# A change to a kernel

A Trainium2 kernel in Tile for eight cores. Each change is traced through the code before it is run; then its result is given, and at the end why.

## The inputs

From the reference program:

~~~python
D_MODEL = 2048
BATCH = 1
SEQ = 512
DEPTH = 1
CHUNK = 64
HEAD_DIM = 128
N_HEADS_SB = 8
N_HEADS_FOX = 8
W_SB = N_HEADS_SB * HEAD_DIM
W_FOX = N_HEADS_FOX * HEAD_DIM
MIX_WIDTH = W_SB + W_FOX
IN_COLS = 3 * W_SB + 3 * W_FOX + N_HEADS_FOX
D_FF = 4 * D_MODEL
Q_BLOCK = 128
EPS = 1e-6
kernel_name = "hybrid_stickbreaking_fox_block"
_drawn_inputs = setup_float32
def setup_float32(seed: int = 0) -> dict:
    key = jax.random.key(0)
    ks = jax.random.split(key, 12)
    f32 = jnp.float32
    x = jax.random.normal(ks[0], (BATCH, SEQ, D_MODEL), f32)
    g_attn = 1.0 + 0.05 * jax.random.normal(ks[1], (DEPTH, D_MODEL), f32)
    w_in = jax.random.normal(ks[2], (DEPTH, D_MODEL, IN_COLS), f32) * D_MODEL ** -0.5
    b_f = jax.random.uniform(ks[3], (DEPTH, N_HEADS_FOX), f32, 1.0, 4.0)
    g_out_sb = 1.0 + 0.05 * jax.random.normal(ks[4], (DEPTH, W_SB), f32)
    g_out_fox = 1.0 + 0.05 * jax.random.normal(ks[5], (DEPTH, W_FOX), f32)
    w_out = jax.random.normal(ks[6], (DEPTH, MIX_WIDTH, D_MODEL), f32) * MIX_WIDTH ** -0.5
    g_mlp = 1.0 + 0.05 * jax.random.normal(ks[7], (DEPTH, D_MODEL), f32)
    w_up = jax.random.normal(ks[8], (DEPTH, D_MODEL, D_FF), f32) * D_MODEL ** -0.5
    w_down = jax.random.normal(ks[9], (DEPTH, D_FF, D_MODEL), f32) * D_FF ** -0.5
    g_final = 1.0 + 0.05 * jax.random.normal(ks[10], (D_MODEL,), f32)
    return {"x": x, "g_attn": g_attn, "w_in": w_in, "b_f": b_f,
            "g_out_sb": g_out_sb, "g_out_fox": g_out_fox, "w_out": w_out,
            "g_mlp": g_mlp, "w_up": w_up, "w_down": w_down, "g_final": g_final}
def setup_float32(seed=0):
    import zlib
    import numpy as np
    out = dict(_drawn_inputs(seed))
    spreads = {}
    factors = {}
    for name, (base, spread) in spreads.items():
        noise = np.random.default_rng([zlib.crc32(name.encode()), seed]).standard_normal(out[name].shape)
        drawn = base * np.exp(spread * noise) if base else spread * noise
        out[name] = __import__('jax').numpy.asarray(drawn.astype(out[name].dtype))
    for name, factor in factors.items():
        out[name] = (out[name] * factor).astype(out[name].dtype)
    return out
def setup_inputs():
    return {k: jnp.asarray(v).astype(jnp.bfloat16) for k, v in setup_float32(0).items()}
~~~

## The kernel

This version passes the check below.

~~~python
import numpy as np
from concourse import mybir, bass
BF = mybir.dt.bfloat16
F32 = mybir.dt.float32
ACT = mybir.ActivationFunctionType
OP = mybir.AluOpType
AX = mybir.AxisListType
EPS = 1e-6
SCALE = 128 ** -0.5
BIG = -1.0e30
def input_shard_spec():
    a = ("core_a", "core_b", "hbm")
    return {"w_up": (None, None, a), "w_down": (None, a, None)}
def kernel(tc, ins, outs):
    nc = tc.nc
    x, w_in, w_out = ins["x"], ins["w_in"], ins["w_out"]
    w_up, w_down = ins["w_up"], ins["w_down"]
    out = outs[0]
    G8 = [list(range(8))]
    sp_pid = nc.sync.partition_id()
    tab = np.zeros((128, 16), np.float32)
    for p in range(128):
        tab[p, p % 16] = 1.0
    tab_d = nc.inline_tensor(tab)
    from contextlib import ExitStack
    es = ExitStack()
    with es:
        cp = es.enter_context(tc.sbuf_pool(name="cp", bufs=1))
        wp = es.enter_context(tc.sbuf_pool(name="wp", bufs=1))
        rp = es.enter_context(tc.sbuf_pool(name="rp", bufs=1))
        sp = es.enter_context(tc.sbuf_pool(name="sp", bufs=2))
        pp = es.enter_context(tc.psum_pool(name="pp", bufs=1))
        def ps(shape, dt=F32):
            return pp.tile(shape, dt, tag="mm", name="mm", bufs=2)
        def pz(shape, dt=F32):
            return pp.tile(shape, dt, tag="pz", name="pz", bufs=4)
        def pt_(shape, dt=F32):
            return pp.tile(shape, dt, tag="pt", name="pt", bufs=2)
        nc.scalar.preload_act_table_set("natural_log_exp_and_others")
        es.enter_context(tc.manual_schedule(engines={mybir.EngineType.PE,mybir.EngineType.DVE,mybir.EngineType.Activation}))
        early = tc.sbuf_pool(name="early", bufs=1)
        ep = early.__enter__()
        xt = []
        for i in range(4):
            xt.append(ep.tile([128, 2048], BF, name=f"x{i}"))
        def load_x(i):
            nc.sync.dma_start(out=xt[i][:], in_=x[0, i * 128:(i + 1) * 128, :])
        def load_w(dst, col, n=128):
            nc.sync.dma_start(
                out=dst,
                in_=w_in[0, :, bass.ds(sp_pid * n + col, n)].rearrange("(k p) c -> p k c", p=128))
        wq_s = ep.tile([128, 16, 128], BF, name="wq_s")
        wk_s = ep.tile([128, 16, 128], BF, name="wk_s")
        wq_f = ep.tile([128, 16, 128], BF, name="wq_f")
        wk_f = ep.tile([128, 16, 128], BF, name="wk_f")
        wvf = ep.tile([128, 16, 129], BF, name="wvf")
        wvs = ep.tile([128, 16, 128], BF, name="wvs")
        load_x(0)
        grow = cp.tile([50, 128], BF, name="grow")
        nc.sync.dma_start(out=grow[0:16, :], in_=ins["g_attn"][0].rearrange("(k p) -> k p", p=128))
        load_x(1)
        load_w(wq_f[:], 3072)
        load_x(2)
        load_x(3)
        load_w(wk_f[:], 4096)
        nc.sync.dma_start(out=grow[16:32, :], in_=ins["g_mlp"][0].rearrange("(k p) -> k p", p=128))
        nc.sync.dma_start(out=grow[32:33, :], in_=ins["g_out_sb"][0:1, bass.ds(sp_pid * 128, 128)])
        nc.sync.dma_start(out=grow[33:34, :], in_=ins["g_out_fox"][0:1, bass.ds(sp_pid * 128, 128)])
        nc.sync.dma_start(out=grow[34:50, :], in_=ins["g_final"][:].rearrange("(k p) -> k p", p=128))
        bfr = cp.tile([128, 1], BF, name="bfr")
        nc.sync.dma_start(out=bfr[:], in_=ins["b_f"][0, bass.ds(sp_pid, 1)].partition_broadcast(128))
        load_w(wvf[:, :, 0:128], 5120)
        load_w(wvf[:, :, 128:129], 6144, 1)
        load_w(wq_s[:], 0)
        load_w(wk_s[:], 1024)
        load_w(wvs[:], 2048)
        tabs = cp.tile([128, 16], F32, name="tabs")
        nc.sync.dma_start(out=tabs[:], in_=tab_d[:])
        wo = wp.tile([128, 2, 2048], BF, name="wo")
        nc.sync.dma_start(out=wo[:, 0, :], in_=w_out[0, bass.ds(sp_pid * 128, 128), :])
        nc.sync.dma_start(out=wo[:, 1, :], in_=w_out[0, bass.ds(sp_pid * 128 + 1024, 128), :])
        xr = cp.tile([64, 2048], BF, name="xr")
        for b in range(4):
            nc.sync.dma_start(out=xr[b * 16:(b + 1) * 16, :], in_=x[0, bass.ds(sp_pid * 16 + b * 128, 16), :])
        wu = []
        for c in range(4):
            t = wp.tile([128, 16, 256], BF, name=f"wu{c}")
            nc.sync.dma_start(out=t[:], in_=w_up[0, :, c * 256:(c + 1) * 256].rearrange("(k p) c -> p k c", p=128))
            wu.append(t)
        wz = cp.tile([128, 512], BF, name="wz")
        nc.vector.memset(wz[:], 0.0)
        g = nc.gpsimd
        ones = cp.tile([128, 128], BF, name="ones")
        g.memset(ones[:], 1.0)
        ident = cp.tile([128, 128], BF, name="ident")
        g.affine_select(out=ident[:], in_=ones[:], pattern=[[-1, 128]], compare_op=OP.is_equal,
                        fill=0.0, base=0, channel_multiplier=1)
        onesf = cp.tile([128, 128], F32, name="onesf")
        g.memset(onesf[:], 1.0)
        identf = cp.tile([128, 128], F32, name="identf")
        g.affine_select(out=identf[:], in_=onesf[:], pattern=[[-1, 128]], compare_op=OP.is_equal,
                        fill=0.0, base=0, channel_multiplier=1)
        epsb = cp.tile([128, 1], F32, name="epsb")
        g.memset(epsb[:], EPS)
        zer = cp.tile([128, 512], BF, name="zer")
        g.memset(zer[:], 0.0)
        nones = cp.tile([128, 128], BF, name="nones")
        g.memset(nones[:], -1.0)
        ntx = cp.tile([128, 128], BF, name="ntx")
        g.affine_select(out=ntx[:], in_=nones[:], pattern=[[1, 128]], compare_op=OP.is_ge,
                        fill=0.0, base=0, channel_multiplier=-1)
        mq = cp.tile([128, 128], BF, name="mq")
        g.affine_select(out=mq[:], in_=zer[:, 0:128], pattern=[[-1, 128]], compare_op=OP.is_ge,
                        fill=BIG, base=0, channel_multiplier=1)
        negm = cp.tile([128, 2, 256], BF, name="negm")
        g.affine_select(out=negm[:], in_=zer[:].rearrange("p (a b) -> p a b", a=2), pattern=[[-128, 2], [1, 256]],
                        compare_op=OP.is_gt, fill=BIG, base=0, channel_multiplier=-1)
        ntri = cp.tile([128, 128], BF, name="ntri")
        g.affine_select(out=ntri[:], in_=nones[:], pattern=[[-1, 128]], compare_op=OP.is_ge,
                        fill=0.0, base=0, channel_multiplier=1)
        bf32 = cp.tile([128, 1], F32, name="bf32")
        g.tensor_copy(bf32[:], bfr[:])
        esel = cp.tile([128, 16], BF, name="esel")
        g.tensor_copy(esel[:], tabs[:])
        def warm(n, w=512):
            if n:
                p = pt_([128, 512])
                for _ in range(n):
                    nc.tensor.matmul(p[:, 0:w], lhsT=wz[:, 0:128], rhs=wz[:, 0:w], start=True, stop=True)
        warm(7)
        gT = cp.tile([128, 16], F32, name="gT")
        gp = pt_([128, 64], BF)
        nc.tensor.transpose(gp[:, 0:16], grow[0:16, :], ident[0:16, 0:16])
        nc.vector.tensor_copy(gT[:], gp[:, 0:16])
        hT = [ep.tile([128, 16, 256], BF, name=f"hT{h}") for h in range(2)]
        def rstd_of(ss, n):
            lnv = sp.tile([128, 1], F32, tag="lnv", name="lnv", bufs=4)
            nc.scalar.activation(lnv[:], ss, ACT.Ln, bias=epsb[:], scale=1.0 / n)
            r = sp.tile([128, 1], F32, tag="rstd", name="rstd", bufs=4)
            nc.scalar.activation(r[:], lnv[:], ACT.Exp, scale=-0.5)
            return r
        rr = [None] * 4
        rb = cp.tile([128, 512], F32, name="rb")
        rbs = cp.tile([128, 512], F32, name="rbs")
        dgt = [None] * 4
        def norm_block(i):
            h, b = i // 2, i % 2
            for kq in range(2):
                tp = pz([128, 8, 128], BF)
                for k in range(8):
                    kk = kq * 8 + k
                    nc.tensor.transpose(tp[:, k, :], xt[i][:, kk * 128:(kk + 1) * 128], ident[:])
                if i == 1 and kq == 1:
                    for k in range(8):
                        nc.scalar.activation(hT[h][:, 8 + k, 128:256], tp[:, k, :], ACT.Copy, scale=gT[:, 8 + k:9 + k])
                else:
                    nc.vector.tensor_tensor(
                        out=hT[h][:, kq * 8:(kq + 1) * 8, b * 128:(b + 1) * 128], in0=tp[:],
                        in1=gT[:, kq * 8:(kq + 1) * 8].unsqueeze(2).to_broadcast([128, 8, 128]), op=OP.mult)
                yield
        def norm_sq(i):
            junk = sp.tile([128, 2048], BF, tag="part", name="part", bufs=2)
            ss = sp.tile([128, 1], F32, tag="ss", name="ss", bufs=4)
            nc.scalar.activation(junk[:], xt[i][:], ACT.Square, accum_out=ss[:])
            lnv = sp.tile([128, 1], F32, tag="lnv", name="lnv", bufs=4)
            nc.scalar.activation(lnv[:], ss[:], ACT.Ln, bias=epsb[:], scale=1.0 / 2048)
            r = cp.tile([128, 1], F32, name=f"rr{i}")
            nc.scalar.activation(r[:], lnv[:], ACT.Exp, scale=-0.5)
            rr[i] = r
        def norm_diag(i):
            dgt[i] = sp.tile([128, 128], F32, tag="dg", name="dg")
            nc.vector.tensor_scalar(out=dgt[i][:], in0=identf[:], scalar1=rr[i][:], scalar2=None, op0=OP.mult)
        def norm_bcast(h):
            p = pt_([128, 2, 128])
            for b in range(2):
                nc.tensor.matmul(p[:, b, :], lhsT=onesf[:], rhs=dgt[2 * h + b][:], start=(b == 0), stop=True,
                                 skip_group_check=True)
            w = slice(h * 256, (h + 1) * 256)
            nc.vector.tensor_copy(rb[:, w], p[:].rearrange("p a b -> p (a b)"))
            nc.vector.tensor_scalar(out=rbs[:, w], in0=rb[:, w], scalar1=SCALE, scalar2=None, op0=OP.mult)
        gT2 = cp.tile([128, 34], F32, name="gT2")
        def gains2():
            gp2 = pt_([128, 64], BF)
            nc.tensor.transpose(gp2[:, 0:50], grow[:, :], ident[0:50, 0:50])
            nc.vector.tensor_copy(gT2[:], gp2[:, 16:50])
        qs = cp.tile([128, 512], BF, name="qs")
        ks = cp.tile([128, 512], BF, name="ks")
        qf = cp.tile([128, 512], BF, name="qf")
        kf = cp.tile([128, 512], BF, name="kf")
        vs = [cp.tile([128, 128], BF, name=f"vs{i}") for i in range(4)]
        vf = [cp.tile([128, 128], BF, name=f"vf{i}") for i in range(4)]
        fl = [cp.tile([128, 2], F32, name=f"fl{h}") for h in range(2)]
        def qkv_t(dst, w, h, sc, pre=None):
            p = ps([128, 256])
            for k in range(16):
                nc.tensor.matmul(p[:], lhsT=w[:, k, :], rhs=hT[h][:, k, :], start=(k == 0), stop=(k == 15))
            if pre is not None:
                pre()
            nc.vector.tensor_tensor(out=dst[:, h * 256:(h + 1) * 256], in0=p[:],
                                    in1=(rbs if sc else rb)[:, h * 256:(h + 1) * 256], op=OP.mult)
        def qkv_v(i, fox_side):
            h, b = i // 2, i % 2
            n = 129 if fox_side else 128
            w = wvf if fox_side else wvs
            p = ps([128, n])
            for k in range(16):
                nc.tensor.matmul(p[:], lhsT=hT[h][:, k, b * 128:(b + 1) * 128], rhs=w[:, k, :],
                                 start=(k == 0), stop=(k == 15))
            if fox_side:
                nc.vector.tensor_scalar(out=fl[h][:, b:b + 1], in0=p[:, 128:129], scalar1=rr[i][:], scalar2=bf32[:],
                                        op0=OP.mult, op1=OP.add)
                nc.scalar.activation(vf[i][:], p[:, 0:128], ACT.Copy, scale=rr[i][:])
            else:
                nc.vector.tensor_scalar(out=vs[i][:], in0=p[:], scalar1=rr[i][:], scalar2=None, op0=OP.mult)
        lfs = []
        dgh = cp.tile([128, 4, 128], BF, name="dgh")
        dgl = cp.tile([128, 4, 128], BF, name="dgl")
        def gates(h):
            ab = sp.tile([128, 2], F32, tag="g_ab", name="g_ab")
            nc.scalar.activation(ab[:], fl[h][:], ACT.Abs)
            e = sp.tile([128, 2], F32, tag="g_e", name="g_e")
            nc.scalar.activation(e[:], ab[:], ACT.Exp, scale=-1.0)
            l = sp.tile([128, 2], F32, tag="g_l", name="g_l")
            nc.scalar.activation(l[:], e[:], ACT.Ln, bias=1.0)
            yield
            lf = sp.tile([128, 2], F32, tag="g_lf", name="g_lf")
            nc.vector.scalar_tensor_tensor(out=lf[:], in0=fl[h][:], scalar=0.0, in1=l[:], op0=OP.min, op1=OP.subtract)
            hib = cp.tile([128, 2], BF, name=f"lfh{h}")
            nc.vector.tensor_copy(hib[:], lf[:])
            lob = cp.tile([128, 2], BF, name=f"lfl{h}")
            nc.vector.tensor_tensor(out=lob[:], in0=lf[:], in1=hib[:], op=OP.subtract)
            lfs.append((hib, lob))
            yield
            cps = pt_([128, 2])
            for b in range(2):
                i = 2 * h + b
                for j in range(i + 1):
                    for t in range(2):
                        nc.tensor.matmul(cps[:, b:b + 1], lhsT=(ntx if j == i else nones)[:],
                                         rhs=lfs[j // 2][t][:, j % 2:j % 2 + 1], start=(b == 0 and j == 0 and t == 0),
                                         stop=True, skip_group_check=True)
            cs = sp.tile([128, 2], F32, tag="g_c", name="g_c")
            nc.vector.tensor_copy(cs[:], cps[:])
            chi = sp.tile([128, 2], BF, tag="g_chi", name="g_chi")
            nc.vector.tensor_copy(chi[:], cs[:])
            clo = sp.tile([128, 2], F32, tag="g_clo", name="g_clo")
            nc.vector.tensor_tensor(out=clo[:], in0=cs[:], in1=chi[:], op=OP.subtract)
            for b in range(2):
                i = 2 * h + b
                nc.vector.tensor_scalar(out=dgh[:, i, :], in0=ident[:], scalar1=cs[:, b:b + 1], scalar2=None, op0=OP.mult)
                nc.vector.tensor_scalar(out=dgl[:, i, :], in0=ident[:], scalar1=clo[:, b:b + 1], scalar2=None, op0=OP.mult)
        mixT = cp.tile([128, 4, 2, 128], BF, name="mixT")
        def head_out(h, head, o, rs):
            ss = sp.tile([128, 2], F32, tag="hss", name="hss", bufs=3)
            for b in range(2):
                junk = sp.tile([128, 128], BF, tag="hj", name="hj")
                nc.scalar.activation(junk[:], o[:, b, :], ACT.Square, accum_out=ss[:, b:b + 1],
                                     **({} if rs is None else {"scale": rs[:, b:b + 1]}))
            lnv = sp.tile([128, 2], F32, tag="hln", name="hln", bufs=3)
            nc.scalar.activation(lnv[:], ss[:], ACT.Ln, bias=epsb[:], scale=1.0 / 128)
            r = sp.tile([128, 2], F32, tag="hr", name="hr", bufs=3)
            nc.scalar.activation(r[:], lnv[:], ACT.Exp, scale=-0.5)
            yield
            on = sp.tile([128, 2, 128], BF, tag="on", name="on", bufs=3)
            for b in range(2):
                if rs is None:
                    nc.vector.tensor_scalar(out=on[:, b, :], in0=o[:, b, :], scalar1=r[:, b:b + 1], scalar2=None,
                                            op0=OP.mult)
                else:
                    nc.vector.tensor_scalar(out=on[:, b, :], in0=o[:, b, :], scalar1=r[:, b:b + 1],
                                            scalar2=rs[:, b:b + 1], op0=OP.mult, op1=OP.mult)
            yield
            tp = pt_([128, 2, 128], BF)
            for b in range(2):
                nc.tensor.transpose(tp[:, b, :], on[:, b, :], ident[:])
            nc.vector.tensor_scalar(out=mixT[:, 2 * h:2 * h + 2, head, :], in0=tp[:],
                                    scalar1=gT2[:, 16 + head:17 + head], scalar2=None, op0=OP.mult)
        def sb(h):
            n2 = h + 1
            q = qs[:, h * 256:(h + 1) * 256]
            zp, hi, lo, abt = {}, {}, {}, {}
            for jp in reversed(range(n2)):
                z = pz([128, 2, 256])
                for jj in range(2):
                    j = 2 * jp + jj
                    nc.tensor.matmul(z[:, jj, :], lhsT=ks[:, j * 128:(j + 1) * 128], rhs=q, start=(jj == 0), stop=True,
                                     skip_group_check=True)
                if jp == h:
                    nc.tensor.matmul(z[:], lhsT=ident[:], rhs=negm[:], start=False, stop=True, skip_group_check=True)
                zp[jp] = z
            def chain(jp):
                ab = sp.tile([128, 2, 256], F32, tag="ab", name="ab")
                nc.scalar.activation(ab[:], zp[jp][:], ACT.Abs)
                nc.scalar.activation(ab[:], ab[:], ACT.Exp, scale=-1.0)
                nc.scalar.activation(ab[:], ab[:], ACT.Ln, bias=1.0)
                abt[jp] = ab
            def split(jp):
                s = sp.tile([128, 2, 256], F32, tag="spl", name="spl")
                nc.vector.scalar_tensor_tensor(out=s[:], in0=zp[jp][:], scalar=0.0, in1=abt[jp][:], op0=OP.max, op1=OP.add)
                th = sp.tile([128, 2, 256], BF, tag="sphi", name="sphi", bufs=3)
                nc.vector.tensor_copy(th[:], s[:])
                tl = sp.tile([128, 2, 256], BF, tag="splo", name="splo", bufs=3)
                nc.vector.tensor_tensor(out=tl[:], in0=s[:], in1=th[:], op=OP.subtract)
                hi[jp] = th
                lo[jp] = tl
            chain(h)
            yield
            if h:
                chain(0)
            yield
            split(h)
            yield
            if h:
                split(0)
            yield
            aT = {}
            for jp in reversed(range(n2)):
                z = zp[jp]
                for jj in range(2):
                    j = 2 * jp + jj
                    seq = [(jq, t) for jq in range(j, 2 * n2) for t in ((hi, lo) if jq == j else (hi,))]
                    for jq, t in seq:
                        nc.tensor.matmul(z[:, jj, :], lhsT=(ntri[:] if jq == j else nones[:]),
                                         rhs=t[jq // 2][:, jq % 2, :], start=False, stop=True,
                                         skip_group_check=True)
                a = sp.tile([128, 2, 256], BF, tag="aT", name="aT", bufs=3)
                nc.scalar.activation(a[:], z[:], ACT.Exp)
                aT[jp] = a
                if jp:
                    yield
            yield
            o = pt_([128, 2, 128])
            for b in range(2):
                i = 2 * h + b
                for j in range(i + 1):
                    nc.tensor.matmul(o[:, b, :], lhsT=aT[j // 2][:, j % 2, b * 128:(b + 1) * 128], rhs=vs[j][:],
                                     start=(b == 0 and j == 0), stop=True, skip_group_check=True)
            yield from head_out(h, 0, o, None)
        def fox(h):
            nm = sp.tile([128, 2], F32, tag="nm", name="nm")
            p = sp.tile([128, 2, 512], BF, tag="pf", name="pf")
            s = sp.tile([128, 2], F32, tag="psm", name="psm")
            zs = []
            z = None
            for b in range(2):
                i = 2 * h + b
                nk = (i + 1) * 128
                if b == 0 or h:
                    z = pz([128, 512])
                    off = 0
                else:
                    off = 128
                first = off == 0
                zz = z[:, off:off + nk]
                nc.tensor.matmul(zz, lhsT=qf[:, i * 128:(i + 1) * 128], rhs=kf[:, 0:nk], start=first, stop=True,
                                 skip_group_check=True)
                for d in (dgh, dgl):
                    nc.tensor.matmul(zz, lhsT=ones[:], rhs=d[:, 0:i + 1, :], start=False, stop=True,
                                     skip_group_check=True)
                nc.tensor.matmul(zz[:, i * 128:nk], lhsT=ident[:], rhs=mq[:], start=False, stop=True,
                                 skip_group_check=True)
                zs.append(zz)
            for b in range(2):
                nc.vector.tensor_reduce(out=nm[:, b:b + 1], in_=zs[b], axis=AX.X, op=OP.max, negate=True)
            for b in range(2):
                nk = (2 * h + b + 1) * 128
                nc.scalar.activation(p[:, b, 0:nk], zs[b], ACT.Exp, bias=nm[:, b:b + 1], accum_out=s[:, b:b + 1])
            yield
            n = 4 * h + 3
            tp = pt_([128, n, 128], BF)
            idx = [(b, j) for b in range(2) for j in range(2 * h + b + 1)]
            for m, (b, j) in enumerate(idx):
                nc.tensor.transpose(tp[:, m, :], p[:, b, j * 128:(j + 1) * 128], ident[:])
            pT = sp.tile([128, 7, 128], BF, tag="pT", name="pT")
            nc.vector.tensor_copy(pT[:, 0:n, :], tp[:])
            rs = sp.tile([128, 2], F32, tag="prs", name="prs")
            nc.vector.reciprocal(rs[:], s[:])
            yield
            o = pt_([128, 2, 128])
            for m, (b, j) in enumerate(idx):
                nc.tensor.matmul(o[:, b, :], lhsT=pT[:, m, :], rhs=vf[j][:], start=(m == 0), stop=True,
                                 skip_group_check=True)
            yield from head_out(h, 1, o, rs)
        def fin_gen(gn):
            for _ in gn:
                pass
        rcv = [rp.tile([128, 2048], BF, name=f"rcv{b}") for b in range(4)]
        hh = [rp.tile([128, 2, 8, 16, 16], BF, name=f"hh{h}") for h in range(2)]
        wT = [cp.tile([128, 16, 16], F32, name=f"wT{b}") for b in range(4)]
        ev2 = [cp.tile([128, 16], F32, name=f"ev2_{b}") for b in range(4)]
        def a2a(cc, sem, dst, src):
            inc = cc.remote_dma_broadcast_einops(dst[:], src[:], remote_sem=sem, rearrange="R (S t) f -> S (R t) f")
            cc.wait_inc(sem, inc, acquire=[dst[:]])
        def evac4(pt, banks):
            for c in range(4):
                if c % 2 == 0:
                    nc.scalar.activation(pt[:, c * 512:(c + 1) * 512], banks[c][:], ACT.Copy)
                else:
                    nc.vector.tensor_copy(pt[:, c * 512:(c + 1) * 512], banks[c][:])
        def outproj(cc, i):
            banks = []
            for c in range(4):
                p = (ps, pz)[c % 2]([128, 512])
                for hd in range(2):
                    nc.tensor.matmul(p[:], lhsT=mixT[:, i, hd, :], rhs=wo[:, hd, c * 512:(c + 1) * 512],
                                     start=(hd == 0), stop=(hd == 1))
                banks.append(p)
            pt = sp.tile([128, 2048], BF, tag="part", name="part", bufs=2)
            evac4(pt, banks)
            a2a(cc, cc.sems[i], rcv[i], pt)
        def sum8(rc, i=None):
            y = pz([128, 16, 16])
            if i is not None:
                for k in range(16):
                    nc.tensor.matmul(y[:, k, :], lhsT=xr[:, k * 128:(k + 1) * 128], rhs=ident[0:64, i * 16:(i + 1) * 16],
                                     start=(k == 0), stop=True, skip_group_check=True)
            for k in range(16):
                nc.tensor.matmul(y[:, k, :], lhsT=rc[:, k * 128:(k + 1) * 128], rhs=esel[:],
                                 start=(k == 0 and i is None), stop=True, skip_group_check=True)
            return y
        def colsum(sq):
            part = sp.tile([128, 16], F32, tag="cs", name="cs")
            nc.vector.tensor_reduce(out=part[:], in_=sq[:].rearrange("p k t -> p t k"), axis=AX.X, op=OP.add)
            yield
            gs = pt_([128, 16])
            nc.tensor.matmul(gs[:], lhsT=onesf[:], rhs=part[:], start=True, stop=True)
            return gs
        def bk(t):
            return t[:].unsqueeze(1).to_broadcast([128, 16, 16])
        def bt(t):
            return t.unsqueeze(2).to_broadcast([128, 16, 16])
        def mid(cc, i):
            h, b = i // 2, i % 2
            y = sum8(rcv[i], i)
            xs = sp.tile([128, 16, 16], BF, tag="xs", name="xs")
            nc.vector.tensor_tensor(out=xs[:], in0=y[:], in1=bt(gT2[:, 0:16]), op=OP.mult)
            inc = cc.remote_dma_broadcast_einops(hh[h][:, b].rearrange("p r k t -> p r (k t)"),
                                                 xs[:].rearrange("p k t -> p (k t)"),
                                                 remote_sem=cc.sems[4 + i], repeat="R p f -> S p R f")
            cc.wait_inc(cc.sems[4 + i], inc, acquire=[hh[h][:, b].rearrange("p r k t -> p r (k t)")])
            sq = sp.tile([128, 16, 16], F32, tag="sqf", name="sqf")
            nc.scalar.activation(sq[:], y[:], ACT.Square)
            yield
            gs = yield from colsum(sq)
            v = sp.tile([128, 16], F32, tag="v2", name="v2")
            nc.vector.tensor_scalar(out=v[:], in0=gs[:], scalar1=1.0 / 2048, scalar2=EPS, op0=OP.mult, op1=OP.add)
            nc.vector.tensor_tensor(out=wT[i][:], in0=y[:], in1=bk(v), op=OP.mult)
            nc.vector.scalar_tensor_tensor(out=ev2[i][:], in0=v[:], scalar=EPS, in1=v[:], op0=OP.mult, op1=OP.mult)
        def up(h, u):
            for f in range(8):
                p = ps([128, 256])
                for k in range(16):
                    nc.tensor.matmul(p[:], lhsT=wu[f // 2][:, k, (f % 2) * 128:(f % 2 + 1) * 128],
                                     rhs=hh[h][:, :, :, k, :], start=(k == 0), stop=(k == 15))
                r = sp.tile([128, 256], BF, tag="ur", name="ur", bufs=3)
                nc.scalar.activation(r[:], p[:], ACT.Relu)
                t = lp.tile([128, 256], BF, tag="u", name="u", bufs=12)
                nc.vector.tensor_tensor(out=t[:], in0=r[:], in1=r[:], op=OP.mult)
                u.append(t)
                yield
        def down(cc, i, u, rcv2, hook=None, cuts=()):
            b = i % 2
            lo = 0
            pt = sp.tile([128, 2048], BF, tag="part", name="part", bufs=2)
            for c in range(4):
                p = ps([128, 512])
                for f in range(8):
                    nc.tensor.matmul(p[:], lhsT=u[f][:, b * 128:(b + 1) * 128], rhs=wd[c][:, f, :],
                                     start=(f == 0), stop=(f == 7))
                if c == 3 and cuts:
                    nc.scalar.activation(pt[:, 1536:1792], p[:, 0:256], ACT.Copy)
                    nc.vector.tensor_copy(pt[:, 1792:2048], p[:, 256:512])
                elif c % 2 == 0:
                    nc.scalar.activation(pt[:, c * 512:(c + 1) * 512], p[:], ACT.Copy)
                else:
                    nc.vector.tensor_copy(pt[:, c * 512:(c + 1) * 512], p[:])
                if c + 1 in cuts or c == 3:
                    hi = (c + 1) * 512
                    sem = cc.sems[i] if c == 3 else cc.sems[8 + cuts.index(c + 1)]
                    inc = cc.remote_dma_broadcast_einops(rcv2[i][:, lo:hi], pt[:, lo:hi], remote_sem=sem,
                                                         rearrange="R (S t) f -> S (R t) f")
                    cc.wait_inc(sem, inc, acquire=[rcv2[i][:, lo:hi]])
                    lo = hi
                if hook is not None and c in hook:
                    hook[c]()
        def final(cc, i, rcv2, fin, ks=((0, 16),)):
            y = pz([128, 16, 16])
            single = len(ks) == 1
            if single:
                sq = sp.tile([128, 16, 16], F32, tag="sqf", name="sqf")
            else:
                sq = sp.tile([128, 16, 16], BF, tag="sq", name="sq")
            s = sp.tile([128, 16, 16], F32, tag="xo", name="xo")
            sg = sp.tile([128, 16, 16], F32, tag="sg", name="sg")
            gs = None if single else pt_([128, 16])
            for k0, k1 in ks:
                for k in range(k0, k1):
                    nc.tensor.matmul(y[:, k, :], lhsT=rcv2[i][:, k * 128:(k + 1) * 128], rhs=esel[:],
                                     start=(k == 0), stop=True, skip_group_check=True)
                w = slice(k0, k1)
                nc.vector.tensor_tensor(out=s[:, w], in0=y[:, w], in1=wT[i][:, w], op=OP.add)
                nc.scalar.activation(sq[:, w], s[:, w], ACT.Square)
                nc.vector.tensor_tensor(out=sg[:, w], in0=s[:, w],
                                        in1=gT2[:, 18 + k0:18 + k1].unsqueeze(2).to_broadcast([128, k1 - k0, 16]),
                                        op=OP.mult)
                yield
                if single:
                    gs = yield from colsum(sq)
                else:
                    for k in range(k0, k1):
                        nc.tensor.matmul(gs[:], lhsT=ones[:], rhs=sq[:, k, :], start=(k == 0), stop=(k == 15))
                if k1 < 16:
                    yield
            m = sp.tile([128, 16], F32, tag="v2", name="v2")
            nc.vector.scalar_tensor_tensor(out=m[:], in0=gs[:], scalar=1.0 / 2048, in1=ev2[i][:], op0=OP.mult, op1=OP.add)
            nc.scalar.activation(m[:], m[:], ACT.Ln)
            r = sp.tile([128, 16], F32, tag="r3", name="r3")
            nc.scalar.activation(r[:], m[:], ACT.Exp, scale=-0.5)
            ft = sp.tile([128, 2, 16, 8], BF, tag="ft", name="ft")
            nc.vector.tensor_tensor(out=ft[:].rearrange("p a t c -> p c a t"),
                                    in0=sg[:].rearrange("p (c a) t -> p c a t", a=2),
                                    in1=r[:].unsqueeze(1).unsqueeze(1).to_broadcast([128, 8, 2, 16]), op=OP.mult)
            yield
            tp = pt_([128, 2, 128], BF)
            for a in range(2):
                nc.tensor.transpose(tp[:, a, :], ft[:, a, :, :].rearrange("p t c -> p (t c)"), ident[:])
            fo = sp.tile([128, 2, 128], BF, tag="fo", name="fo")
            nc.vector.tensor_copy(fo[:], tp[:])
            yield
            inc = cc.remote_dma_broadcast_einops(fin[i][:], fo[:].rearrange("p a d -> p (a d)"),
                                                 remote_sem=cc.sems[4 + i], repeat="R p f -> S p R f")
            cc.wait_inc(cc.sems[4 + i], inc, acquire=[fin[i][:]])
            nc.sync.dma_start(
                out=out[0, i * 128:(i + 1) * 128, :].rearrange("(r t) (c d) -> (t c) r d", r=8, c=8),
                in_=fin[i][:])
        with tc.collective(replica_groups=G8, shared_outs=[t[:] for t in rcv] + [t[:] for t in hh], sems=8) as cc:
            fin_gen(norm_block(0))
            norm_sq(0)
            warm(2)
            fin_gen(norm_block(1))
            norm_sq(1)
            norm_sq(2)
            norm_sq(3)
            warm(7)
            def pre01():
                n2 = norm_block(2)
                next(n2)
                norm_diag(0)
                norm_diag(1)
                fin_gen(n2)
                norm_bcast(0)
            def pre23():
                norm_diag(2)
                norm_diag(3)
                norm_bcast(1)
            qkv_t(qf, wq_f, 0, 1, pre01)
            fin_gen(norm_block(3))
            gains2()
            warm(6)
            ga, gb = gates(0), gates(1)
            s0, s1 = sb(0), sb(1)
            f0, f1 = fox(0), fox(1)
            m0, m1, m2, m3 = [mid(cc, i) for i in range(4)]
            qkv_t(kf, wk_f, 0, 0)
            qkv_t(qf, wq_f, 1, 1, pre23)
            qkv_t(kf, wk_f, 1, 0)
            qkv_t(qs, wq_s, 0, 1)
            qkv_t(ks, wk_s, 0, 0)
            qkv_v(0, 1)
            next(s0)
            qkv_v(1, 1)
            next(ga)
            qkv_v(2, 1)
            next(ga)
            qkv_v(3, 1)
            next(gb)
            fin_gen(ga)
            qkv_t(qs, wq_s, 1, 1)
            next(gb)
            next(s0)
            next(s0)
            next(f0)
            qkv_t(ks, wk_s, 1, 0)
            fin_gen(gb)
            next(s0)
            next(s0)
            next(s1)
            next(s1)
            next(f1)
            qkv_v(0, 0)
            next(f0)
            qkv_v(1, 0)
            next(s0)
            next(s1)
            qkv_v(2, 0)
            next(f0)
            next(s0)
            next(s1)
            qkv_v(3, 0)
            next(f0)
            fin_gen(s0)
            next(s1)
            next(f1)
            fin_gen(f0)
            outproj(cc, 0)
            next(s1)
            next(f1)
            outproj(cc, 1)
            next(s1)
            next(f1)
            next(s1)
            next(m0)
            fin_gen(f1)
            fin_gen(s1)
            next(m1)
            outproj(cc, 2)
            next(m0)
            next(m1)
            outproj(cc, 3)
            fin_gen(m0)
            fin_gen(m1)
            early.__exit__(None, None, None)
            lp = es.enter_context(tc.sbuf_pool(name="lp", bufs=1))
            wd = [lp.tile([128, 8, 512], BF, name=f"wd{c}") for c in range(4)]
            fin = [lp.tile([128, 8, 256], BF, name=f"fin{b}") for b in range(4)]
            u0 = []
            g0 = up(0, u0)
            next(g0)
            next(m2)
            next(g0)
            next(m2)
            next(m3)
            next(g0)
            fin_gen(m2)
            next(m3)
            for c in range(4):
                nc.vector.tensor_copy(wd[c][0:1, 0, 0:1], ident[0:1, 0:1])
            for c in range(4):
                nc.sync.dma_start(out=wd[c][:], in_=w_down[0, :, c * 512:(c + 1) * 512].rearrange("(k p) c -> p k c", p=128))
            next(g0)
            fin_gen(m3)
            fin_gen(g0)
        rcv2 = rcv
        with tc.collective(replica_groups=G8, shared_outs=[t[:] for t in rcv2] + [t[:] for t in fin], sems=9) as cc:
            down(cc, 0, u0, rcv2)
            down(cc, 1, u0, rcv2)
            u1 = []
            g1 = up(1, u1)
            e0, e1, e2 = [final(cc, i, rcv2, fin) for i in range(3)]
            e3 = final(cc, 3, rcv2, fin, ((0, 12), (12, 16)))
            next(g1)
            next(e0)
            next(g1)
            next(e0)
            next(e1)
            next(g1)
            next(e0)
            next(e1)
            next(g1)
            fin_gen(e0)
            next(e1)
            next(g1)
            fin_gen(e1)
            fin_gen(g1)
            down(cc, 2, u1, rcv2)
            down(cc, 3, u1, rcv2, {0: lambda: next(e2), 1: lambda: next(e2), 2: lambda: next(e2), 3: lambda: next(e2)}, (3,))
            next(e3)
            next(e3)
            fin_gen(e2)
            fin_gen(e3)
~~~

## The check

Each version is built for the chip and then run in the instruction-level simulator with its race detector on. The run must end, and the outputs must be finite and agree with the reference within bounds. A version can fail by a data race, a semaphore race, a deadlock, NaN or inf, wrong values, a read of memory that it has not written, or a refusal by the build. The simulator fills memory that was never written with NaN and refuses most reads of bytes that still belong to an earlier tile. Tile gives a tile its slot at its first write; tiles of one tag take their slots in the order in which the code first writes them, while other ready work may be reordered; a deadlock over slots is found when the kernel is built. The race detector takes semaphore waits and drains, with what follows from them, as order. Queue order serves between TensorE's matmuls and transposes, except in the row-tile case below; on another engine it does not order a compute instruction's write after an earlier compute instruction's read, whatever the distance. It also counts as data races, when nothing orders them, two engines on one PSUM bank and 32-partition quadrant, reads included; two matmuls from different row tiles of one tiling mode into one bank and quadrant; and two Pool instructions in which different Q7 cores both read or both write the same 16 partitions, the cores being counted from each operand's start partition. A wait on an engine's compute instruction covers its earlier compute instructions. Most reads of SBUF or PSUM bytes last written under another tensor's name are refused, padding included.

## Change 1, to the kernel above

~~~diff
--- before.py
+++ after.py
@@ -45,10 +45,13 @@
             xt.append(ep.tile([128, 2048], BF, name=f"x{i}"))
         def load_x(i):
             nc.sync.dma_start(out=xt[i][:], in_=x[0, i * 128:(i + 1) * 128, :])
-        def load_w(dst, col, n=128):
-            nc.sync.dma_start(
-                out=dst,
-                in_=w_in[0, :, bass.ds(sp_pid * n + col, n)].rearrange("(k p) c -> p k c", p=128))
+        def load_w(dst, col, n=128, parts=1):
+            st = 16 // parts
+            for a in range(0, 16, st):
+                nc.sync.dma_start(
+                    out=dst[:, a:a + st, :],
+                    in_=w_in[0, a * 128:(a + st) * 128, bass.ds(sp_pid * n + col, n)]
+                    .rearrange("(k p) c -> p k c", p=128))
         wq_s = ep.tile([128, 16, 128], BF, name="wq_s")
         wk_s = ep.tile([128, 16, 128], BF, name="wk_s")
         wq_f = ep.tile([128, 16, 128], BF, name="wq_f")
@@ -59,10 +62,10 @@
         grow = cp.tile([50, 128], BF, name="grow")
         nc.sync.dma_start(out=grow[0:16, :], in_=ins["g_attn"][0].rearrange("(k p) -> k p", p=128))
         load_x(1)
-        load_w(wq_f[:], 3072)
+        load_w(wq_f[:], 3072, parts=2)
         load_x(2)
         load_x(3)
-        load_w(wk_f[:], 4096)
+        load_w(wk_f[:], 4096, parts=2)
         nc.sync.dma_start(out=grow[16:32, :], in_=ins["g_mlp"][0].rearrange("(k p) -> k p", p=128))
         nc.sync.dma_start(out=grow[32:33, :], in_=ins["g_out_sb"][0:1, bass.ds(sp_pid * 128, 128)])
         nc.sync.dma_start(out=grow[33:34, :], in_=ins["g_out_fox"][0:1, bass.ds(sp_pid * 128, 128)])
@@ -143,21 +146,20 @@
         rb = cp.tile([128, 512], F32, name="rb")
         rbs = cp.tile([128, 512], F32, name="rbs")
         dgt = [None] * 4
-        def norm_block(i):
+        def norm_block(i, kq, eng):
             h, b = i // 2, i % 2
-            for kq in range(2):
-                tp = pz([128, 8, 128], BF)
-                for k in range(8):
-                    kk = kq * 8 + k
-                    nc.tensor.transpose(tp[:, k, :], xt[i][:, kk * 128:(kk + 1) * 128], ident[:])
-                if i == 1 and kq == 1:
-                    for k in range(8):
-                        nc.scalar.activation(hT[h][:, 8 + k, 128:256], tp[:, k, :], ACT.Copy, scale=gT[:, 8 + k:9 + k])
-                else:
-                    nc.vector.tensor_tensor(
-                        out=hT[h][:, kq * 8:(kq + 1) * 8, b * 128:(b + 1) * 128], in0=tp[:],
-                        in1=gT[:, kq * 8:(kq + 1) * 8].unsqueeze(2).to_broadcast([128, 8, 128]), op=OP.mult)
-                yield
+            tp = pz([128, 8, 128], BF)
+            for k in range(8):
+                kk = kq * 8 + k
+                nc.tensor.transpose(tp[:, k, :], xt[i][:, kk * 128:(kk + 1) * 128], ident[:])
+            if eng:
+                for k in range(kq * 8, kq * 8 + 8):
+                    nc.scalar.activation(hT[h][:, k, b * 128:(b + 1) * 128], tp[:, k % 8, :], ACT.Copy,
+                                         scale=gT[:, k:k + 1])
+            else:
+                nc.vector.tensor_tensor(
+                    out=hT[h][:, kq * 8:(kq + 1) * 8, b * 128:(b + 1) * 128], in0=tp[:],
+                    in1=gT[:, kq * 8:(kq + 1) * 8].unsqueeze(2).to_broadcast([128, 8, 128]), op=OP.mult)
         def norm_sq(i):
             junk = sp.tile([128, 2048], BF, tag="part", name="part", bufs=2)
             ss = sp.tile([128, 1], F32, tag="ss", name="ss", bufs=4)
@@ -397,7 +399,7 @@
                     nc.scalar.activation(pt[:, c * 512:(c + 1) * 512], banks[c][:], ACT.Copy)
                 else:
                     nc.vector.tensor_copy(pt[:, c * 512:(c + 1) * 512], banks[c][:])
-        def outproj(cc, i):
+        def outproj(i):
             banks = []
             for c in range(4):
                 p = (ps, pz)[c % 2]([128, 512])
@@ -407,6 +409,8 @@
                 banks.append(p)
             pt = sp.tile([128, 2048], BF, tag="part", name="part", bufs=2)
             evac4(pt, banks)
+            return pt
+        def send(cc, i, pt):
             a2a(cc, cc.sems[i], rcv[i], pt)
         def sum8(rc, i=None):
             y = pz([128, 16, 16])
@@ -534,29 +538,31 @@
                 out=out[0, i * 128:(i + 1) * 128, :].rearrange("(r t) (c d) -> (t c) r d", r=8, c=8),
                 in_=fin[i][:])
         with tc.collective(replica_groups=G8, shared_outs=[t[:] for t in rcv] + [t[:] for t in hh], sems=8) as cc:
-            fin_gen(norm_block(0))
+            norm_block(0, 0, 0)
+            norm_block(0, 1, 1)
+            warm(1)
+            norm_block(1, 0, 0)
+            norm_block(1, 1, 0)
             norm_sq(0)
-            warm(2)
-            fin_gen(norm_block(1))
             norm_sq(1)
-            norm_sq(2)
-            norm_sq(3)
-            warm(7)
+            warm(3)
             def pre01():
-                n2 = norm_block(2)
-                next(n2)
+                norm_block(2, 0, 0)
+                norm_block(2, 1, 0)
                 norm_diag(0)
                 norm_diag(1)
-                fin_gen(n2)
                 norm_bcast(0)
             def pre23():
+                norm_sq(2)
+                norm_sq(3)
                 norm_diag(2)
                 norm_diag(3)
                 norm_bcast(1)
             qkv_t(qf, wq_f, 0, 1, pre01)
-            fin_gen(norm_block(3))
+            norm_block(3, 0, 0)
+            norm_block(3, 1, 1)
             gains2()
-            warm(6)
+            warm(3)
             ga, gb = gates(0), gates(1)
             s0, s1 = sb(0), sb(1)
             f0, f1 = fox(0), fox(1)
@@ -587,36 +593,40 @@
             next(s1)
             next(s1)
             next(f1)
+            next(s1)
             qkv_v(0, 0)
             next(f0)
             qkv_v(1, 0)
+            next(s1)
+            qkv_v(2, 0)
             next(s0)
-            next(s1)
-            qkv_v(2, 0)
             next(f0)
+            qkv_v(3, 0)
+            next(s1)
+            next(f1)
             next(s0)
-            next(s1)
-            qkv_v(3, 0)
             next(f0)
+            next(s1)
             fin_gen(s0)
-            next(s1)
+            fin_gen(f0)
+            p0 = outproj(0)
+            send(cc, 0, p0)
             next(f1)
-            fin_gen(f0)
-            outproj(cc, 0)
-            next(s1)
-            next(f1)
-            outproj(cc, 1)
+            p1 = outproj(1)
+            send(cc, 1, p1)
             next(s1)
             next(f1)
             next(s1)
             next(m0)
             fin_gen(f1)
             fin_gen(s1)
+            p2 = outproj(2)
             next(m1)
-            outproj(cc, 2)
+            send(cc, 2, p2)
             next(m0)
+            p3 = outproj(3)
+            send(cc, 3, p3)
             next(m1)
-            outproj(cc, 3)
             fin_gen(m0)
             fin_gen(m1)
             early.__exit__(None, None, None)
@@ -663,7 +673,8 @@
             fin_gen(e1)
             fin_gen(g1)
             down(cc, 2, u1, rcv2)
-            down(cc, 3, u1, rcv2, {0: lambda: next(e2), 1: lambda: next(e2), 2: lambda: next(e2), 3: lambda: next(e2)}, (3,))
+            down(cc, 3, u1, rcv2, {1: lambda: next(e2), 2: lambda: next(e2), 3: lambda: next(e2)}, (3,))
+            next(e2)
             next(e3)
             next(e3)
             fin_gen(e2)
~~~

### Trace

1. The diff, hunk by hunk.
 - `load_w` gains `parts`. It now issues `parts` DMAs, each over `16 // parts` k-blocks of `dst` and the matching rows of `w_in`.
 - `wq_f` and `wk_f` are loaded with `parts=2`.
 - `norm_block` becomes a plain function `(i, kq, eng)`. It takes one `pz` tile per call and evacuates it on ScalarE (`eng=1`) or VectorE.
 - `outproj(i)` returns `pt`, and `send` calls `a2a`. Tag `part`, semaphores 0..3.
 - Prologue order: norm blocks, `norm_sq(2)` and `norm_sq(3)` move into `pre23`, and the warm counts change. Tags `pz`, `pt`, `part`, `dg`.
 - Attention order: the `next` calls of `s0`, `s1`, `f0`, `f1` move among the `qkv_v` calls, and the outproj/mid order changes. Tags `pz`, `pt`, `mm`.
 - Tail: `e2` loses hook 0 and gains one `next(e2)` after `down`.

2. `load_w`. With `parts=2`, `st` is 8 and `a` takes 0 and 8. The writes are `dst[:, 0:8, :]` from rows 0..1023 and `dst[:, 8:16, :]` from rows 1024..2047, and k runs 8 in each. With `parts=1`, `a=0` covers all 16. The one-column gate load `wvf[:, :, 128:129]` becomes `dst[:, 0:16, :]`, the same region. Every byte that `qkv_t` reads is written, under the same name. This closes.

3. `norm_block`. The call (0,1,1) takes k = 8..15, reads `tp[:, k % 8, :]` for slots 0..7 and writes `hT[0][:, 8..15, 0:128]`, scaled by `gT[:, k:k+1]`. Calls (0,0), (1,0), (1,1), (2,0), (2,1), (3,0) and (3,1) cover the rest: 4 blocks by 2 halves, all eight present. `hT[0]` is complete before `qkv_t(qf, wq_f, 0, ...)`, and `hT[1]` before `qkv_t(qf, wq_f, 1, ...)`. Each `pz` tile is evacuated inside its own call, so four slots suffice. A ScalarE copy of PSUM with a per-partition scale is legal, its output being in SBUF.

4. Are `rr[2]` and `rr[3]` set before use? `pre23` calls `norm_sq(2)` and `norm_sq(3)` before `norm_diag(2)` and `norm_diag(3)`. The later readers are `qkv_v(2,1)`, `qkv_v(3,1)`, `qkv_v(2,0)` and `qkv_v(3,0)`, which come after `qkv_t(qf, wq_f, 1, 1, pre23)`. `rr[0]` and `rr[1]` are set before `pre01`. Tag `dg` has two slots, and `dgt[2]` reuses `dgt[0]`'s after `norm_bcast(0)` has read it. This closes.

5. Segment counts. `sb(0)` yields 7 times: z/chain, empty, split, empty, aT, o with squares, on. The last segment is tp. `sb(1)` yields 8: z/chain, chain, split, split, aT(1), aT(0), o, on. `fox` yields 4: z, tp/pT, o with squares, on. The new order from `f1`'s first step is:
 s1.3, qkv_v(0,0), f0.2, qkv_v(1,0), s1.4, qkv_v(2,0), s0.6, f0.3, qkv_v(3,0), s1.5, f1.2, s0.7, f0.4, s1.6, s0 end, f0 end, outproj(0), f1.3, outproj(1), s1.7, f1.4, s1.8, m0.1, f1 end, s1 end, outproj(2), m1.1.
 No generator is exhausted by a `next`. s0.6 reads `vs[0]` and `vs[1]`, written by then; s1.7 reads all four. `outproj(0)` follows both heads' `mixT` writes.

6. `pz` slots, four. At f1.1 the live tiles are s1's two z tiles plus fox's two. s0's z is released by its exp in s0.5 and f0's by its exp in f0.1. `outproj(0)` takes two `pz` tiles after s1.6, so s1's z tiles are gone. Later y0, y1 and `outproj(3)`'s two make exactly four. This fits.

7. `pt` slots: `pp.tile(shape, dt, tag="pt", name="pt", bufs=2)`. The sequence of tiles from f0.2 on is:
 - f0.2: `tp`, read by `nc.vector.tensor_copy(pT[:, 0:n, :], tp[:])` in the same segment, so released there.
 - s0.6: `o = pt_([128, 2, 128])`. It is read by ScalarE Square in this segment and, after the yield, by `nc.vector.tensor_scalar(out=on[:, b, :], in0=o[:, b, :], ...)` in s0.7. It is live until s0.7.
 - f0.3: `o = pt_(...)`, likewise live until f0.4's `on` on VectorE.
 - f1.2: `tp = pt_([128, n, 128], BF)` with n = 7, so 7 × 128 × 2 = 1792 bytes, one bank. Its first write is the first `nc.tensor.transpose` of f1.2.
 At f1.2 both `pt` slots hold the two `o` tiles, since s0.7 and f0.4 come after f1.2 in the new order. Is there a way out?

8. Can the earlier release be reached? The first slot to become free is s0's `o`, after s0.7's two VectorE `tensor_scalar` ops. In the code these are issued after f1.2's VectorE ops, `tensor_copy(pT, tp)` and `reciprocal`. The `pT` copy reads f1.2's `tp`, so it needs the seven transposes; these need the slot; the slot needs s0.7 on VectorE, queued behind the `pT` copy. That is a cycle: PE transpose → VectorE `on` (s0.7) → VectorE `pT` copy → PE transpose.

9. Could the scheduler place s0.7's `on` ops ahead of the `pT` copy? They depend only on `r` and `o`, so a free scheduler might. But the line `tc.manual_schedule(engines={PE, DVE, Activation})` covers these engines and, by its name, keeps their code order. The Trainium skill's PSUM page also states VectorE's queue is strict FIFO, so nothing at run time moves them either. In the old order f0.3, s0.7 and f0.4 all precede f1.2, with at most two `pt` tiles live, so the cycle is new.

10. Remaining places. Collective order is a2a 0, 1, mid 0, mid 1, a2a 2, 3, as before, because `send(cc, 2, p2)` follows m1.1. `part` with two slots: p2 waits for send 0 and p3 for send 1, both issued earlier. `e2` still gets four `next` calls and then `fin_gen`; its four yields match.

11. Weighing. The loads, norm blocks, `pz` and collectives hold. In f1.2 a third `pt` tile is wanted while two are held by reads later on the same ordered VectorE stream. This follows from the code order on every run and is met when slots are assigned at build. The forecast is a deadlock over the `pt` slots.

Verdict before the run: it deadlocks (chance of passing: 4 in 100).

### Result

The version deadlocked.

~~~text
concourse.bass_interp.DeadlockException: Deadlock detected!
Tile pt_883 (needed by I-884, InstMatmult from kernel.py::375) is waiting for a slot of tag 'pt' (without tag= or offset=, a tile's tag is its name) of pool 'pp' (bufs=2); all of that tag's slots are held by pt_832, pt_845.
If the tiles on a line above must be live at the same time, raise bufs= for their tag or give some of them another tag.
Core 0, ins I-885, InstMatmult from kernel.py::375 deadlocked waiting for instruction I-884, InstMatmult from kernel.py::375 to start in instruction I-885
Core 0, ins I-886, InstMatmult from kernel.py::375 deadlocked waiting for instruction I-884, InstMatmult from kernel.py::375 to start in instruction I-886
Core 0, ins I-888, InstMatmult from kernel.py::375 deadlocked waiting for instruction I-885, InstMatmult from kernels/tile_own_c
~~~

## Trying a fix

Step 8 found it. Line 375 is fox's `nc.tensor.transpose`; pt_883 is the `tp` of f1.2 and I-884 its first write, while the holders pt_832 and pt_845 are the `o` tiles of s0.6 and f0.3. The repair must put s0.7's reads before f1.2 on VectorE.

~~~diff
--- before.py
+++ after.py
@@ -604,6 +604,6 @@
             qkv_v(3, 0)
             next(s1)
+            next(s0)
             next(f1)
-            next(s0)
             next(f0)
             next(s1)
~~~

The `on` operations of s0.7 now precede f1.2's `pT` copy on VectorE, so s0's `o` frees a slot for the seven transposes. That copy frees it again, and f0.4 frees the other slot. Later at most two `pt` tiles live, the `o` of f1.3 and s1.7. The counts of `next` calls stay the same. The remaining risk is a fault in the moved collective steps or the split loads that the deadlock hid. Chance of passing: 90 in 100.

The patched version passed the check.

The run confirms that ordering s0.7 before f1.2 removes the deadlock; the risk in the collective steps and split loads did not show in this check, and the patched version was not run on a chip. The try said that the repair must move s0.7's reads; by the code, moving f0.4 ahead of f1.2 would free a slot as well, so this is one repair and not the only one. The patch cures the fault for the check. It gives up one detail of the change, f1.2 ahead of s0.7, while f1.2 still precedes f0.4. No other printed place needs the same mend.

## Why change 1 failed

The rule that decides the case comes from the code and the message together: a tile waits at its first write until a slot of its tag is released, and the release may not depend on that write. With both slots of the tag taken, it is enough here that one holder's last read precedes the new tile's dependents on VectorE, since the other inputs of that read do not depend on the new tile. Before the change both `on` steps, s0.7 and f0.4, stood ahead of `fox(1)`'s second step.

On a chip. The build stops while the instructions are being ordered, so no program exists and nothing reaches a chip.

The trace in hindsight. Steps 7 and 8 decided it and hold. The step counts (7, 8 and 4 yields), the order of the `next` calls, the 1792 bytes and the `pz` count recount correctly. Step 9 inferred from the name `manual_schedule` that code order is kept; the result bears this out, since no reordering freed a slot. The places cleared in steps 2 to 4, 6 and 10 stand unaltered in the patched version, as does the order of step 5 apart from the one moved call.

To carry over. When generator steps are reordered under a manual schedule, list the tiles of each tag live at every first write, and check that at least one slot is freed by ops that do not wait in any way (here it was through data and the kept order of VectorE) for the waiting tile's first write or for an op that needs it.
